# Start phase reworked: VectorE order fixed by hand across the norm statistics, gain copies, low-part subtractions and first query projections

A Trainium2 kernel in Tile, reviewed for correctness before it was run.

## The reference

~~~python
import jax, jax.numpy as jnp
from jax import lax
import numpy as np
D_MODEL = 2048
BATCH = 1
SEQ = 512
DEPTH = 1
DEC_BATCH = 8
DEC_SEQ = 4
PAST_LEN = 512
PAGE_SIZE = 128
N_META = 16
D_ATTN = D_MODEL // 2
HEAD_DIM = 128
N_HEADS = D_ATTN // HEAD_DIM
D_CONV = D_MODEL // 2
CONV_WIDTH = 3
Q_BLOCK = 128
RMS_EPS = 1e-6
SB_BIAS_INIT = -7.0
SPLIT_SIZES = (D_ATTN, D_ATTN, D_ATTN, D_ATTN, D_CONV, D_CONV, D_CONV, D_CONV, D_MODEL, D_MODEL)
IN_COLS = sum(SPLIT_SIZES)
kernel_name = "stickbreak_shortconv_parallel_hybrid_step"
def rmsnorm(x, g):
    xf = x.astype(jnp.float32)
    y = xf * lax.rsqrt(jnp.mean(xf * xf, axis=-1, keepdims=True) + RMS_EPS)
    return (y * g.astype(jnp.float32)).astype(x.dtype)
def split_offsets():
    return [int(v) for v in np.cumsum(SPLIT_SIZES)[:-1]]
def stick_breaking(q, k, v, q_pos, k_pos, b_sb):
    z = (jnp.einsum('bqhd,bkhd->bhqk', q, k).astype(jnp.float32) * (HEAD_DIM ** -0.5)
         + b_sb.astype(jnp.float32)[None, :, None, None])
    mask = k_pos[None, :] < q_pos[:, None]
    log_keep = jnp.where(mask, jax.nn.log_sigmoid(-z), 0.0)
    after = lax.cumsum(log_keep, axis=3, reverse=True) - log_keep
    attn = jnp.where(mask, jnp.exp(jax.nn.log_sigmoid(z) + after), 0.0)
    return jnp.einsum('bhqk,bkhd->bqhd', attn.astype(v.dtype), v)
def attend_prompt(q, k, v, b_sb):
    b, t = q.shape[0], q.shape[1]
    nqb = -(-t // Q_BLOCK)
    pad = nqb * Q_BLOCK - t
    qp = jnp.pad(q, ((0, 0), (0, pad), (0, 0), (0, 0)))
    qb = qp.reshape(b, nqb, Q_BLOCK, N_HEADS, HEAD_DIM).transpose(1, 0, 2, 3, 4)
    q_pos = jnp.arange(nqb * Q_BLOCK).reshape(nqb, Q_BLOCK)
    k_pos = jnp.arange(t)
    out = lax.map(lambda a: stick_breaking(a[0], k, v, a[1], k_pos, b_sb), (qb, q_pos))
    return out.transpose(1, 0, 2, 3, 4).reshape(b, nqb * Q_BLOCK, N_HEADS, HEAD_DIM)[:, :t]
def causal_conv(u_ext, w, b):
    length = u_ext.shape[1] - (CONV_WIDTH - 1)
    y = b
    for i in range(CONV_WIDTH):
        y = y + w[i] * u_ext[:, i:i + length]
    return y
def mixer_layer(x, conv_hist, attend, g_pre, w_in, b_sb, b_gate, w_conv, b_conv, w_pa, w_pc, w_out, g_post):
    bsz, t = x.shape[0], x.shape[1]
    h = rmsnorm(x, g_pre)
    q, k, v, ga, cb, cc, ch, gc, ma, mc = jnp.split(h @ w_in, split_offsets(), axis=-1)
    q = q.reshape(bsz, t, N_HEADS, HEAD_DIM)
    k = k.reshape(bsz, t, N_HEADS, HEAD_DIM)
    v = v.reshape(bsz, t, N_HEADS, HEAD_DIM)
    a = attend(q, k, v, b_sb).reshape(bsz, t, D_ATTN) * jax.nn.silu(ga)
    u = cc * ch
    u_ext = jnp.concatenate([conv_hist.astype(u.dtype), u], axis=1)
    c = cb * causal_conv(u_ext, w_conv, b_conv) * jax.nn.silu(gc)
    merged = (jax.nn.sigmoid(ma + b_gate[:D_MODEL]) * (a @ w_pa)
              + jax.nn.sigmoid(mc + b_gate[D_MODEL:]) * (c @ w_pc))
    y = x + rmsnorm(merged @ w_out, g_post)
    return y, k, v, u_ext[:, -(CONV_WIDTH - 1):]
def setup_inputs(seed: int = 0) -> dict:
    key = jax.random.key(seed)
    ks = jax.random.split(key, 20)
    n_pages = PAST_LEN // PAGE_SIZE
    n_used = DEC_BATCH * n_pages
    n_pool = n_used + (n_used + 3) // 4
    perm = jax.random.permutation(ks[0], n_pool)
    page_table = perm[:n_used].reshape(DEC_BATCH, n_pages).astype(jnp.int32)
    nrm = lambda k, s, sc: jax.random.normal(k, s, jnp.float32) * sc
    return {
        "x_prompt": nrm(ks[1], (BATCH, SEQ, D_MODEL), 1.0),
        "x_sample": nrm(ks[2], (DEC_BATCH, DEC_SEQ, D_MODEL), 1.0),
        "cache_k": nrm(ks[3], (DEPTH, n_pool, PAGE_SIZE, N_HEADS, HEAD_DIM), 1.0),
        "cache_v": nrm(ks[4], (DEPTH, n_pool, PAGE_SIZE, N_HEADS, HEAD_DIM), 1.0),
        "state_conv": nrm(ks[5], (DEPTH, DEC_BATCH, CONV_WIDTH - 1, D_CONV), 1.0),
        "page_table": page_table,
        "meta_tokens": nrm(ks[6], (N_META, D_MODEL), 1.0),
        "g_pre": 1.0 + nrm(ks[7], (DEPTH, D_MODEL), 0.02),
        "w_in": nrm(ks[8], (DEPTH, D_MODEL, IN_COLS), D_MODEL ** -0.5),
        "b_sb": SB_BIAS_INIT + nrm(ks[16], (DEPTH, N_HEADS), 0.1),
        "b_gate": nrm(ks[9], (DEPTH, 2 * D_MODEL), 0.02),
        "w_conv": nrm(ks[10], (DEPTH, CONV_WIDTH, D_CONV), CONV_WIDTH ** -0.5),
        "b_conv": nrm(ks[11], (DEPTH, D_CONV), 0.02),
        "w_pa": nrm(ks[12], (DEPTH, D_ATTN, D_MODEL), D_ATTN ** -0.5),
        "w_pc": nrm(ks[13], (DEPTH, D_CONV, D_MODEL), D_CONV ** -0.5),
        "w_out": nrm(ks[14], (DEPTH, D_MODEL, D_MODEL), D_MODEL ** -0.5),
        "g_post": 1.0 + nrm(ks[15], (DEPTH, D_MODEL), 0.02),
    }
def reference(x_prompt, x_sample, cache_k, cache_v, state_conv, page_table, meta_tokens,
              g_pre, w_in, b_sb, b_gate, w_conv, b_conv, w_pa, w_pc, w_out, g_post):
    bsz = x_prompt.shape[0]
    dec_b = x_sample.shape[0]
    meta = jnp.broadcast_to(meta_tokens[None].astype(x_prompt.dtype), (bsz, N_META, D_MODEL))
    xp = jnp.concatenate([meta, x_prompt], axis=1)
    xs = x_sample
    kp_l, vp_l, cp_l, ks_l, vs_l, cs_l = [], [], [], [], [], []
    for l in range(DEPTH):
        lw = (g_pre[l], w_in[l], b_sb[l], b_gate[l], w_conv[l], b_conv[l], w_pa[l], w_pc[l], w_out[l], g_post[l])
        zero_hist = jnp.zeros((bsz, CONV_WIDTH - 1, D_CONV), xp.dtype)
        xp, kp, vp, cp = mixer_layer(xp, zero_hist, attend_prompt, *lw)
        k_past = cache_k[l][page_table].reshape(dec_b, -1, N_HEADS, HEAD_DIM)
        v_past = cache_v[l][page_table].reshape(dec_b, -1, N_HEADS, HEAD_DIM)
        def attend_sample(q, k, v, bias, k_past=k_past, v_past=v_past):
            kf = jnp.concatenate([k_past.astype(k.dtype), k], axis=1)
            vf = jnp.concatenate([v_past.astype(v.dtype), v], axis=1)
            q_pos = k_past.shape[1] + jnp.arange(q.shape[1])
            k_pos = jnp.arange(kf.shape[1])
            return stick_breaking(q, kf, vf, q_pos, k_pos, bias)
        xs, ks_, vs_, cs_ = mixer_layer(xs, state_conv[l], attend_sample, *lw)
        kp_l.append(kp); vp_l.append(vp); cp_l.append(cp)
        ks_l.append(ks_); vs_l.append(vs_); cs_l.append(cs_)
    y_prompt = xp[:, N_META:]
    y_sample = xs
    return (y_prompt, y_sample, jnp.stack(kp_l), jnp.stack(vp_l), jnp.stack(cp_l),
            jnp.stack(ks_l), jnp.stack(vs_l), jnp.stack(cs_l))
_drawn_inputs = setup_inputs
def setup_inputs(seed=0):
    import zlib
    import numpy as np
    out = dict(_drawn_inputs(seed))
    spreads = {}
    factors = {'b_sb': 8.0, 'b_gate': 8.0, 'b_conv': 3.676, 'g_post': 3.875}
    for name, (base, spread) in spreads.items():
        noise = np.random.default_rng([zlib.crc32(name.encode()), seed]).standard_normal(out[name].shape)
        drawn = base * np.exp(spread * noise) if base else spread * noise
        out[name] = __import__('jax').numpy.asarray(drawn.astype(out[name].dtype))
    for name, factor in factors.items():
        out[name] = (out[name] * factor).astype(out[name].dtype)
    return out
~~~

## The kernel before

This version passed the check below.

Parts that the change does not touch are left out, as marked.

~~~python
from contextlib import ExitStack
import concourse.bass as bass
import concourse.tile as tile
from concourse import mybir
from concourse.masks import make_identity
from concourse._compat import with_exitstack
F32 = mybir.dt.float32
F32R = mybir.dt.float32r
I32 = mybir.dt.int32
AF = mybir.ActivationFunctionType
ALU = mybir.AluOpType
PSUM = bass.MemoryType.PSUM
DRAM = bass.MemoryType.DRAM
P = 128
D = 2048
KD = D // P
NMETA = 16
SEQ = 512
TP = NMETA + SEQ
DB, DT = 8, 4
TS = DB * DT
T = TP + TS
HC = 280
HM = NMETA // 2
ALL = ((0, HC), (HC, T))
QRY = ((HM, HC), (HC + HM, T))
TQ = T - NMETA
HQ = TQ // 2
HU = HQ + 2
PQ = SEQ
XT = ((((128, "p", 0),), ((0, 128, HM),)),
# ... lines 32 to 35 left out
H = 8
DA = 1024
NPG = 4
NPOOL = 40
EPS = 1e-6
DEC1 = 6
SCRATCH = 4096
FIRST = (2, 3, 4, 0, 1)
WARM = (8, 8)
NOW = 4
LNEXP = "natural_log_exp_and_others"
SCALE = P ** -0.5
GATE_Q, GATE_K, GATE_V, GATE_GA = 0, 1024, 2048, 3072
COL_CB, COL_CC, COL_CH, COL_GC, COL_MA, COL_MC = 4096, 5120, 6144, 7168, 8192, 10240
# ... lines 50 to 56 left out
):
# ... lines 58 to 67 left out
    const = ctx.enter_context(tc.tile_pool(name="const", bufs=1))
    dram = ctx.enter_context(tc.tile_pool(name="dram", bufs=1, space=DRAM))
    wraw = ctx.enter_context(tc.tile_pool(name="wraw", bufs=5))
    whl = ctx.enter_context(tc.tile_pool(name="whl", bufs=3))
    tok = ctx.enter_context(tc.tile_pool(name="tok", bufs=1))
    ps = ctx.enter_context(tc.tile_pool(name="ps", bufs=1, space=PSUM))
    def mm_ps():
        return ps.tile([P, 512], F32, tag="mm", name="mm", bufs=3)
    def z_ps():
        return ps.tile([P, 512], F32, tag="z", name="z", bufs=3)
    def o_ps():
        return ps.tile([P, 512], F32, tag="o", name="o", bufs=1)
    def t_ps():
        return ps.tile([P, 512], F32, tag="t", name="tp", bufs=1)
    qt_scr = dram.tile([H, P, TQ], F32, name="qt_scr")
    ident = const.tile([P, P], F32, name="ident")
    make_identity(nc, ident)
    eps_c = const.tile([P, 1], F32, name="eps_c")
    dve.memset(eps_c, EPS)
    zero_c = const.tile([P, 1], F32, name="zero_c")
    dve.memset(zero_c, 0.0)
    one_c = const.tile([P, 1], F32, name="one_c")
    dve.memset(one_c, 1.0)
    neg_one = const.tile([P, P], F32R, name="neg_one")
    dve.memset(neg_one.bitcast(F32), -1.0)
    neg_u = const.tile([P, P], F32R, name="neg_u")
    h_hi = tok.tile([P, KD, T], F32R, tag="A", name="h_hi")
    h_lo = tok.tile([P, KD, T], F32R, tag="B", name="h_lo")
    def load_x(xt, i):
        r = 0
        for n, src, r0 in XT[i][0]:
            nc.sync.dma_start(xt[r:r + n, :], {"p": xp, "m": meta_tokens, "s": xs}[src][r0:r0 + n, :])
            r += n
    def rstd_of(eng, out, ss, tmp, n, w=1):
        v, r, t = (tmp[:n, i * w:(i + 1) * w] for i in range(3))
        eng.tensor_scalar(out=v, in0=ss, scalar1=1.0 / D, scalar2=EPS, op0=ALU.mult, op1=ALU.add)
        act.activation(r, ss, AF.Ln, bias=eps_c[:n], scale=1.0 / D)
        act.activation(r, r, AF.Exp, scale=-0.5)
        eng.tensor_mul(t, r, r)
        eng.tensor_mul(t, t, v)
        eng.tensor_scalar(out=t, in0=t, scalar1=-0.5, scalar2=1.5, op0=ALU.mult, op1=ALU.add)
        eng.tensor_mul(out, r, t)
    stx = ExitStack()
    sp = stx.enter_context(tc.tile_pool(name="start", bufs=2))
    g_bc = sp.tile([P, D], F32, name="g_bc", bufs=1)
    tri = sp.tile([P, P], F32, name="tri", bufs=1)
    dve.memset(tri, -1.0)
    pool.affine_select(out=tri, in_=tri, pattern=[[-1, P]], compare_op=ALU.is_ge,
                       fill=0.0, base=0, channel_multiplier=1)
    dve.tensor_copy(neg_u, tri)
    act.preload_act_table_set(LNEXP)
    g_row = sp.tile([1, D], F32, name="g_row", bufs=1)
    act.dma_start(g_row, g_pre)
    one_row = sp.tile([1, P], F32, name="one_row", bufs=1)
    dve.memset(one_row, 1.0)
    def warm_up(n):
        pt = t_ps()
        for _ in range(n):
            tc.keep_in_program_order(pe.matmul(pt, lhsT=neg_one, rhs=neg_one.unsqueeze(1).broadcast_to([P, 4, P]),
                                               start=True, stop=True))
    warm_up(WARM[0])
    for c, mk in enumerate((mm_ps, mm_ps, mm_ps, z_ps)):
        pt = mk()
        tc.keep_in_program_order(pe.matmul(pt, lhsT=one_row, rhs=g_row[:, c * 512:(c + 1) * 512],
                                           start=True, stop=True))
        dve.tensor_copy(g_bc[:, c * 512:(c + 1) * 512], pt)
    start_ps = [z_ps, z_ps, o_ps, t_ps]
    warm_up(WARM[1])
    def norm_stats(i):
        n = sum(r[0] for r in XT[i][0])
        xt = sp.tile([P, D], F32, name="xt", bufs=3)[:n]
        load_x(xt, i)
        ss = sp.tile([P, 1], F32, name="ss", bufs=4)[:n]
        sq = sp.tile([P, D], F32, name="sq", bufs=1)[:n]
        rs = sp.tile([P, 1], F32, name="rs", bufs=4)[:n]
        tmp = sp.tile([P, 4], F32, name="rtmp", bufs=4)
        with tc.high_priority():
            act.activation(sq, xt, AF.Square, accum_out=ss)
            rstd_of(dve, rs, ss, tmp, n)
        return n, xt, rs
    def norm_half(i, c, n, xt, rs):
        hn = sp.tile([P, D // 2], F32, name="hn", bufs=4)[:n]
        cs = slice(c * 1024, (c + 1) * 1024)
        dve.scalar_tensor_tensor(out=hn, in0=xt[:, cs], scalar=rs, in1=g_bc[:n, cs],
                                 op0=ALU.mult, op1=ALU.mult)
        for kq in range(2):
            pt = start_ps[2 * c + kq]()
            pv = pt[:, :4 * n].rearrange("p (k t) -> p k t", t=n)
            for k in range(4):
                pe.transpose(out=pv[:, k, :], in_=hn[:, (4 * kq + k) * P:(4 * kq + k + 1) * P],
                             identity=ident[:n, :n])
            k0 = 8 * c + 4 * kq
            for r0, r1, t0 in XT[i][1]:
                dst = (slice(None), slice(k0, k0 + 4), slice(t0, t0 + r1 - r0))
                act.copy(h_hi[dst], pv[:, :, r0:r1])
                dve.tensor_sub(h_lo[dst], pv[:, :, r0:r1], h_hi.bitcast(F32)[dst])
    def weights(srcs, pools=None):
        units = []
        for s, pl in zip(srcs, pools or [whl] * len(srcs)):
            raw = wraw.tile([P, 8, P], F32, tag="raw", name="raw")
            nc.sync.dma_start(raw, s.rearrange("(k p) c -> p k c", p=P))
            hi = pl.tile([P, 8, P], F32R, tag="hi", name="whi")
            lo = pl.tile([P, 8, P], F32R, tag="lo", name="wlo")
            act.copy(hi, raw)
            dve.tensor_sub(lo, raw, hi.bitcast(F32))
            units.append((hi, lo))
        return units
    def gemm_into(outs, units, rhs, ranges):
        nk = 8 * len(units)
        for o, (t0, t1) in zip(outs, ranges):
            for k in range(nk):
                hi, lo = units[k // 8]
                whi, wlo = hi[:, k % 8, :], lo[:, k % 8, :]
                rh, rl = rhs(k)
                for n, (w, r) in enumerate(((whi, rh), (whi, rl), (wlo, rh))):
                    pe.matmul(o, lhsT=w, rhs=r[:, t0:t1],
                              start=(k == 0 and n == 0), stop=(k == nk - 1 and n == 2))
    def gemm(units, rhs, ranges):
        outs = [mm_ps()[:, :t1 - t0] for t0, t1 in ranges]
        gemm_into(outs, units, rhs, ranges)
        return outs
    def win_srcs(c):
        return [win[0:1024, c:c + P], win[1024:2048, c:c + P]]
    def h_rhs(k):
        return h_hi[:, k, :], h_lo[:, k, :]
    def proj(c, ranges):
        return gemm(weights(win_srcs(c)), h_rhs, ranges)
    def qparts(outs):
        return [(o, slice(i * HQ, (i + 1) * HQ)) for i, o in enumerate(outs)]
    def nparts(outs):
        a, b = outs
        return [(a[:, HM:HC], slice(NMETA, NMETA + HQ)), (b[:, HM:HC], slice(NMETA + HQ, T)),
                (a[:, 0:HM], slice(0, HM)), (b[:, 0:HM], slice(HM, NMETA))]
    START = ((HM, HM + 256), (HM + 256, T))
    q_o = {}
    def q_first(h, pools=None):
        ws = weights(win_srcs(GATE_Q + h * P), pools)
        o = mm_ps()[:, :256]
        gemm_into([o], ws, h_rhs, (START[0],))
        qf = sp.tile([P, 256], F32, name="qf", bufs=2)
        act.activation(qf, o, AF.Copy, scale=SCALE)
        pool.dma_start(qt_scr[h][:, 0:256], qf)
        return ws
    stats = [norm_stats(i) for i in (0, 1)]
    for c in range(2):
        for i in range(2):
            norm_half(i, c, *stats[i])
    for h in FIRST[:-2]:
        q_first(h)
    for i in (4, 2, 3):
        stats = norm_stats(i)
        for c in range(2):
            norm_half(i, c, *stats)
    kept = [q_first(FIRST[-2]), q_first(FIRST[-1], (whl, sp))]
    for h, ws in zip(FIRST[-2:], kept):
        q_o[h] = mm_ps()[:, :START[1][1] - START[1][0]]
        gemm_into([q_o[h]], ws, h_rhs, (START[1],))
    stx.close()
    bsb = const.tile([P, H], F32, name="bsb")
    bg = const.tile([P, 32], F32, name="bg")
    wcv = const.tile([P, 4, 8], F32, name="wcv")
    stc = const.tile([P, 8, 16], F32, name="stc")
    pt_i = const.tile([1, DB * NPG], I32, name="pt_i")
    pool.dma_start(bsb, b_sb.broadcast_to([P, H]))
    pool.dma_start(pt_i, page_table.rearrange("b p -> (b p)").unsqueeze(0))
    with tc.tile_pool(name="tbl", bufs=1) as tp:
        bg_n = tp.tile([32, P], F32, name="bg_n")
        pool.dma_start(bg_n, b_gate.rearrange("o (j p) -> (o j) p", p=P))
        wc_n = tp.tile([32, P], F32, name="wc_n")
        pool.dma_start(wc_n[0:24, :], w_conv.rearrange("o i (j p) -> (o i j) p", p=P))
        pool.dma_start(wc_n[24:32, :], b_conv.rearrange("o (j p) -> (o j) p", p=P))
        st_n = tp.tile([16, DA], F32, name="st_n")
# ... lines 240 to 249 left out
    sg_scr = dram.tile([H, P, TQ], F32, name="sg_scr")
    a_scr = dram.tile([NOW, P, PQ], F32, name="a_scr")
    k_scr = dram.tile([H, P, T], F32, name="k_scr")
    vn_scr = dram.tile([H, TP, P], F32, name="vn_scr")
    v_scr = dram.tile([TS, DA], F32, name="v_scr")
    c_scr = dram.tile([8, P, TQ], F32, name="c_scr")
    gate_scr = dram.tile([KD, P, 2, TQ], F32, name="gate_scr")
    q_scr = dram.tile([TS, DA], F32, name="q_scr")
    z_new = const.tile([TS, DB, H, DT], F32, name="z_new")
    sg_s = const.tile([P, H, TS], F32, name="sg_s")
    def softplus_parts(e, l, r, t, src, bias, neg_bias=None):
        act.activation(e, src, AF.Abs, bias=bias)
        act.activation(e, e, AF.Exp, scale=-1.0)
        act.activation(l, e, AF.Ln, bias=one_c[:e.shape[0]])
        act.activation(r, src, AF.Relu, bias=bias)
        dve.tensor_scalar(out=t, in0=e, scalar1=1.0, scalar2=-1.0, op0=ALU.add, op1=ALU.add)
        dve.tensor_sub(t, e, t)
        dve.tensor_add(r, r, l)
        dve.tensor_add(r, r, t)
    dctx, d3ctx, hctx, nctx = (ExitStack() for _ in range(4))
    dp = dctx.enter_context(tc.tile_pool(name="dec", bufs=1, side="right"))
    z_all = dp.tile([P, NPG, DB, H, DT], F32, name="z_all")
    hp = hctx.enter_context(tc.tile_pool(name="heads", bufs=2, side="right"))
    qs_all = hp.tile([P, H, TS], F32, name="qs_all", bufs=1)
    def split_evac(hi, lo, raw_hi, raw_lo, scale=None):
        if scale is None:
            act.copy(hi, raw_hi)
            dve.tensor_sub(lo, raw_lo, hi.bitcast(F32))
        else:
            act.activation(hi, raw_hi, AF.Copy, scale=scale)
            dve.scalar_tensor_tensor(out=lo, in0=raw_lo, scalar=scale, in1=hi.bitcast(F32),
                                     op0=ALU.mult, op1=ALU.subtract)
    def natural(raw, nat, nat_s):
        pt = t_ps()
        for st in range(4):
            pe.transpose(out=pt[:, st * P:(st + 1) * P], in_=raw[:, st * P:(st + 1) * P], identity=ident)
        act.copy(nat[:, 0:4, :].rearrange("p a b -> p (a b)"), pt)
        pt = t_ps()
        pe.transpose(out=pt[0:16, 0:P], in_=raw[:, 512:TP], identity=ident)
        pe.transpose(out=pt[0:TS, P:2 * P], in_=raw[:, TP:T], identity=ident)
        dve.tensor_copy(nat[0:16, 4, :], pt[0:16, 0:P])
        dve.tensor_copy(nat_s, pt[0:TS, P:2 * P])
    BLK = {}
# ... lines 293 to 295 left out
    GW = {"A": 512, "B": 416, "C": 416}
    GROUPS = ("B", "C", "A")
    def tiles_of(g):
        return [(st, *BLK[st][1:]) for st in BLK if BLK[st][0] == g]
    def q_proj(h):
        qr = hp.tile([P, TQ], F32, name="qr", bufs=2)
        q0 = 0
        if h in FIRST:
            o = q_o[h] if h in q_o else proj(GATE_Q + h * P, START[1:])[0]
            q0, n = 256, HQ - 256
            blocks = ((o[:, 0:n], slice(q0, HQ)), (o[:, n + HM:], slice(HQ, TQ)))
        else:
            blocks = qparts(proj(GATE_Q + h * P, QRY))
        for ob, s in blocks:
            act.activation(qr[:, s], ob, AF.Copy, scale=SCALE)
# ... lines 311 to 314 left out
        qn = hp.tile([TS, P], F32, name="qn", bufs=1)
        act.copy(qn, pt[0:TS, 0:P])
        pool.dma_start(q_scr[:, h * P:(h + 1) * P], qn)
    def outputs(dst, dst_s, h, nat, nat_s):
        pool.dma_start(dst[0, 0, 0:512, h, :].rearrange("(a p) d -> p a d", p=P), nat[:, 0:4, :])
        pool.dma_start(dst[0, 0, 512:TP, h, :], nat[0:16, 4, :])
        pool.dma_start(dst_s[0, :, :, h, :].rearrange("b t d -> (b t) d"), nat_s)
    def k_split(pl, kr):
        khi = pl.tile([P, T], F32R, name="khi")
        klo = pl.tile([P, T], F32R, name="klo")
        split_evac(khi, klo, kr, kr)
        return khi, klo
    def v_split(pl, vn):
        vhi = pl.tile([P, 5, P], F32R, name="vhi", bufs=1)
        vlo = pl.tile([P, 5, P], F32R, name="vlo", bufs=1)
# ... lines 330 to 332 left out
    def k_proj(h):
        o = proj(GATE_K + h * P, ALL)
        kr = hp.tile([P, T], F32, name="raw", bufs=2)
        for ob, s in nparts(o):
            act.copy(kr[:, s], ob)
        kn = hp.tile([P, 5, P], F32, name="nat", bufs=1)
        ks = hp.tile([TS, P], F32, name="ks", bufs=1)
        natural(kr, kn, ks)
        outputs(k_prompt, k_sample, h, kn, ks)
        zz = z_ps()[0:TS, 0:TS]
        pe.matmul(zz, lhsT=kr[:, TP:T], rhs=qs_all[:, h, :], start=True, stop=True)
        act.activation(z_new[:, :, h, :], zz.rearrange("p (b t) -> p b t", t=DT), AF.Identity,
                       bias=bsb[0:TS, h:h + 1])
        return kr
    def v_proj(h, pl=None):
        o = proj(GATE_V + h * P, ALL)
        vr = hp.tile([P, T], F32, name="raw", bufs=2)
        for ob, s in nparts(o):
            act.copy(vr[:, s], ob)
        vn = hp.tile([P, 5, P], F32, name="nat", bufs=1)
        vs = hp.tile([TS, P], F32, name="ks", bufs=1)
        natural(vr, vn, vs)
        outputs(v_prompt, v_sample, h, vn, vs)
        pool.dma_start(v_scr[:, h * P:(h + 1) * P], vs)
        if pl is None:
            pool.dma_start(vn_scr[h][0:512].rearrange("(a p) d -> p a d", p=P), vn[:, 0:4, :])
            pool.dma_start(vn_scr[h][512:TP], vn[0:16, 4, :])
            return None
        return v_split(pl, vn)
    def attend(pl, h, khi, klo, vhi, vlo, qr):
        qhi = pl.tile([P, T], F32R, name="qhi")
        qlo = pl.tile([P, T], F32R, name="qlo")
# ... lines 365 to 367 left out
        for g in GROUPS:
            zt = z_ps()[:, :GW[g]]
            for st, c0, n, ts, m in tiles_of(g):
# ... lines 371 to 373 left out
                for i, (l, r) in enumerate(((khi, qhi), (khi, qlo), (klo, qhi))):
                    pe.matmul(zt[:m, c0:c0 + n], lhsT=l[:, s0:s0 + m], rhs=r[:, ts:ts + n],
                              start=(c0 == 0 and i == 0), stop=(i == 2), skip_group_check=True)
            gt[g] = zt
        def tl(name, g, dt=F32):
            return pl.tile([P, GW[g]], dt, name=name + str(GW[g]), bufs=1 if g == "A" else 2)
# ... lines 380 to 386 left out
        for g in GROUPS:
            zt = gt[g]
            e, l, r, t = tl("e", g), tl("l", g), tl("r", g), tl("lo", g)
            softplus_parts(e, l, r, t, zt, b)
            mask(r, g)
            rhi, rlo = tl("hi", g, F32R), tl("lo", g, F32R)
            split_evac(rhi, rlo, r, r)
            for st, c0, n, ts, m in tiles_of(g):
                rs_[st] = r[:m, c0:c0 + n]
                sp_[st] = (rhi[:m, c0:c0 + n], rlo[:m, c0:c0 + n])
            if g == "C":
                for st in (3, 2, 1):
                    later = rs_[st + 1]
                    m, n = later.shape
                    n0 = rs_[st].shape[1]
                    dve.tensor_add(rs_[st][:m, n0 - n:], rs_[st][:m, n0 - n:], later)
                    if st == 3:
                        continue
                    gs, w = ("C", 416) if st == 2 else ("B", 400)
                    src = r if st == 2 else r_b
                    shi, slo = tl("l", gs, F32R), tl("e", gs, F32R)
                    split_evac(shi[:, :w], slo[:, :w], src[:, :w], src[:, :w])
# ... lines 409 to 416 left out
        for g in GROUPS:
            zt = gt[g]
            for st, c0, n, ts, m in tiles_of(g):
# ... lines 420 to 423 left out
                for i, (o, l, x) in enumerate(ops):
                    pe.matmul(o, lhsT=l, rhs=x, start=False, stop=(i == len(ops) - 1), skip_group_check=True)
        for g in GROUPS:
            zt = gt[g]
            A = tl("e", g)
            act.activation(A, zt, AF.Exp, bias=b)
            mask(A, g)
            ahi, alo = tl("hi", g, F32R), tl("lo", g, F32R)
            split_evac(ahi, alo, A, A)
            for st, c0, n, ts, m in tiles_of(g):
                for i, (l, x) in enumerate(((vhi, ahi), (vhi, alo), (vlo, ahi))):
                    pe.matmul(ot[:, ts - NMETA:ts - NMETA + n], lhsT=l[:m, st, :], rhs=x[:m, c0:c0 + n],
                              start=False, stop=(g == GROUPS[-1] and i == 2), skip_group_check=True)
        return ot
    def head_now(h):
        qr = hp.tile([P, TQ], F32, name="qr", bufs=2)[:, 0:PQ]
# ... lines 440 to 448 left out
        at = np_.tile([P, PQ], F32, name="at", bufs=1)
# ... lines 450 to 456 left out
    page_reg = {}
    def page_load(t, cache, b, pg, cs):
        i = b * NPG + pg
        if i not in page_reg:
            page_reg[i] = pool.value_load(pt_i[0:1, i:i + 1], min_val=0, max_val=NPOOL - 1)
        pool.dma_start(t, cache[bass.ds(page_reg[i], 1), :, cs].rearrange("o s c -> (o s) c"))
    def decode_steps():
        units = [(hf, b) for hf in range(2) for b in range(DB)]
        for said, part in (("part", units[:DEC1]), ("logits", units[DEC1:])):
            with tc.tile_pool(name="dec1", bufs=2, side="right") as d1:
                for hf, b in part:
                    cs = slice(hf * 512, (hf + 1) * 512)
                    qts = []
                    for i in range(2):
                        qt = d1.tile([P, 2, 512], F32, name="qb", bufs=3)
                        r0 = b * DT + 2 * i
                        pool.dma_start(qt, q_scr[r0:r0 + 2, cs].unsqueeze(0).broadcast_to([P, 2, 512]))
                        qts.append(qt)
                    for pg in range(NPG):
                        kt = d1.tile([P, 512], F32, name="kpage", bufs=3)
                        page_load(kt, kc, b, pg, cs)
                        for i, qt in enumerate(qts):
                            pr = d1.tile([P, 2, 512], F32, name="pr", bufs=2)
                            tc.keep_in_program_order(
                                dve.tensor_mul(pr, kt.unsqueeze(1).broadcast_to([P, 2, 512]), qt))
                            n = 2 if i == 0 else int(said == "logits" and pg % 2)
                            if n:
                                for t in range(n):
                                    for h in range(4):
                                        junk = d1.tile([P, P], F32, name="junk", bufs=1)
# ... lines 487 to 494 left out
        BHT = DB * H * DT
# ... lines 496 to 500 left out
        def mask_new(x):
            x3 = x.rearrange("p (b h t) -> p b h t", b=DB, h=H)
            pool.affine_select(out=x3, in_=x3, pattern=[[DT, DB], [0, H], [1, DT]], compare_op=ALU.is_gt,
                               fill=0.0, base=0, channel_multiplier=-1)
            pool.affine_select(out=x3, in_=x3, pattern=[[-DT, DB], [0, H], [0, DT]], compare_op=ALU.is_ge,
                               fill=0.0, base=0, channel_multiplier=1)
        with tc.tile_pool(name="dec2", bufs=1, side="right") as d2:
            def tl(name, n=1):
                return d2.tile([P, n * BHT], F32, name=name)
            e, l, r, t = tl("de", 4), tl("dl", 4), tl("dr", 4), tl("dt", 4)
            S = tl("dS")
            dve.tensor_copy(S.rearrange("p (b h t) -> p b h t", b=DB, h=H),
                            bsb.unsqueeze(1).unsqueeze(3).broadcast_to([P, DB, H, DT]))
            for pg in range(NPG):
                dve.tensor_add(flat(z_all[:, pg]), flat(z_all[:, pg]), S)
            tc.keep_in_program_order(act.preload_act_table_set(LNEXP))
            dve.memset(S, 0.0)
            rn = S[:TS]
# ... lines 519 to 521 left out
            pn = z_ps()[:TS, :BHT]
            pe.matmul(pn, lhsT=neg_u.bitcast(F32)[:TS, :TS], rhs=rn, start=True, stop=True)
            dve.tensor_add(zn, pn, zn)
            act.activation(zn, zn, AF.Exp)
            mask_new(zn)
            yield
            for pg in reversed(range(NPG)):
                rp = r[:, pg * BHT:(pg + 1) * BHT]
                pz = z_ps()[:, :BHT]
                pe.matmul(pz, lhsT=neg_u.bitcast(F32), rhs=rp, start=True, stop=False)
                pe.matmul(pz, lhsT=neg_one.bitcast(F32), rhs=S, start=False, stop=True)
                dve.tensor_add(flat(z_all[:, pg]), pz, flat(z_all[:, pg]))
                act.activation(flat(A_all[:, pg]), flat(z_all[:, pg]), AF.Exp)
                if pg > 0:
                    dve.tensor_add(S, S, rp)
        yield "weights"
        d3 = d3ctx.enter_context(tc.tile_pool(name="dec3", bufs=1, side="right"))
        An = zn.rearrange("p (b x) -> p b x", b=DB)
        vflat = d3.tile([TS, DA], F32, name="v_new")
        pool.dma_start(vflat, v_scr)
        for g in range(2):
            for hf in range(2):
                cs = slice(hf * 512, (hf + 1) * 512)
                po = t_ps()
                for pg in range(NPG + 1):
                    if pg < NPG:
                        vts = []
                        for j in range(4):
                            vt = d3.tile([P, 512], F32, name="vpage", bufs=8)
                            page_load(vt, vc, 4 * g + j, pg, cs)
                            vts.append(vt)
                        if g + hf + pg == 0:
                            yield "values"
                    for j in range(4):
                        bb = 4 * g + j
                        if pg < NPG:
                            lhs, rhs = A_all[:, pg, bb].rearrange("p h t -> p (h t)"), vts[j]
                        else:
                            lhs, rhs = An[:, bb, :], vflat[:, cs]
                        pe.matmul(po[32 * j:32 * (j + 1), :], lhsT=lhs, rhs=rhs, start=(pg == 0),
                                  stop=(pg == NPG), tile_position=(0, 32 * j), skip_group_check=True)
                    if pg < NPG:
                        yield
                ob = d3.tile([P, 512], F32, name="ob")
# ... lines 566 to 569 left out
                for hh in range(4):
                    h = 4 * hf + hh
                    src = pt[:, hh * P:(hh + 1) * P].rearrange("p (j h t) -> p j h t", h=H, t=DT)[:, :, h, :]
                    ss = slice(16 * g, 16 * (g + 1))
                    dve.tensor_mul(sg_s[:, h, ss].rearrange("p (j t) -> p j t", t=DT), src,
                                   sg_s[:, h, ss].rearrange("p (j t) -> p j t", t=DT))
                yield
    dec = decode_steps()
    dec_at = set()
    def dec_step(n=1, until="end"):
        for _ in range(n):
            if dec_at & {"end", until}:
                return
            dec_at.add(next(dec, "end"))
    n_group = [0]
    def dec_group():
        n = n_group[0] = n_group[0] + 1
        if n <= 29:
            dec_step(1 if 4 < n <= 20 else 1 + n % 2, "logits")
        elif n == 30:
            dec_step(64, "weights")
        else:
            dec_step(1)
    np_ = nctx.enter_context(tc.tile_pool(name="now", bufs=2))
    tc.keep_in_program_order(act.preload_act_table_set(LNEXP))
    for h in range(NOW):
        q_proj(h)
# ... lines 597 to 603 left out
    ttp = tctx.enter_context(tc.tile_pool(name="tt", bufs=1))
    t_hi = [ttp.tile([P, 8, HU], F32R, name=f"t_hi{i}") for i in range(3)]
    t_lo = [ttp.tile([P, 8, HU], F32R, name=f"t_lo{i}") for i in range(3)]
    h_f, l_f = h_hi.bitcast(F32), h_lo.bitcast(F32)
    def blk(x, i, j):
        return x[:, 8 * i:8 * i + 8, (j + 1) * HC - HU:(j + 1) * HC]
    def t_split(hi, lo, x):
        act.copy(hi, x)
        dve.tensor_sub(lo, x, hi.bitcast(F32))
    with tc.tile_pool(name="tsum", bufs=2, side="right") as tsp:
        r1 = tsp.tile([P, 8, HU], F32, name="r1", bufs=1)
        for c in range(0, 8, 2):
            def part(x, *ij):
                return (blk(x, *ij) if ij else x)[:, c:c + 2]
            r, x, y = part(r1), *(tsp.tile([P, 2, HU], F32, name=n) for n in "xy")
            dve.tensor_sub(r, part(h_f, 0, 0), part(h_f, 0, 1))
# ... lines 620 to 630 left out
        for c in range(0, 8, 2):
            t_split(blk(h_hi, 0, 1)[:, c:c + 2], blk(h_lo, 0, 1)[:, c:c + 2], r1[:, c:c + 2])
    hctx.close()
    def w_load(src):
        raw = wraw.tile([P, 8, P], F32, tag="raw", name="raw")
        nc.sync.dma_start(raw, src.rearrange("(k p) c -> p k c", p=P))
        return raw
    def w_split(x):
        hi = whl.tile([P, 8, P], F32R, tag="hi", name="whi")
        lo = whl.tile([P, 8, P], F32R, tag="lo", name="wlo")
        act.copy(hi, x)
        dve.tensor_sub(lo, x, hi.bitcast(F32))
        return hi, lo
    def gate_out(j, w, g):
        pool.dma_start(gate_scr[j][:, w, :], g)
    def gate_bias(j, w):
        return bg[:, KD * w + j:KD * w + j + 1]
    def pair(c, n):
# ... lines 649 to 651 left out
        def rb(i, j):
            return lambda k: (h_hi[:, 8 * i + k, slice(*hs[j])], h_lo[:, 8 * i + k, slice(*hs[j])])
        def rt(i):
            return lambda k: (t_hi[i][:, k, HU - n:HU], t_lo[i][:, k, HU - n:HU])
        def product(o, w, rhs, start, stop):
            hi, lo = w
            for k in range(8):
                rh, rl = rhs(k)
                for m, (l, r) in enumerate(((hi, rh), (hi, rl), (lo, rh))):
                    pe.matmul(o, lhsT=l[:, k, :], rhs=r, start=(start and k == 0 and m == 0),
                              stop=(stop and k == 7 and m == 2), skip_group_check=True)
        x, q, y = mm_ps()[:, :n], mm_ps()[:, :n], o_ps()[:, :n]
        s = sp2.tile([P, 8, P], F32, name="s")
        def tmp(name):
            return sp2.tile([P, HU], F32, name=name)[:, :n]
        product(x, w_split(w11), rb(0, 0), True, False)
        dve.tensor_add(s, w21, w22)
        product(q, w_split(s), rb(0, 1), True, False)
        act.activation(y, x, AF.Copy, scale=-1.0)
        dve.tensor_add(s, s, w11)
        product(y, w_split(s), rt(0), False, False)
        s5 = tmp("s5")
        act.copy(s5, q)
        product(x, w_split(w12), rb(1, 0), False, True)
        s2 = tmp("s2")
        act.copy(s2, y)
        yield 0, 0, x
        dve.tensor_add(w21, w21, w11)
        product(y, w_split(w21), rt(1), False, False)
        c22 = tmp("c")
        dve.tensor_sub(c22, y, s5)
        yield 1, 1, c22
        dve.tensor_add(s, s, w12)
        product(q, w_split(s), rb(1, 1), False, True)
        c12 = tmp("c")
        dve.tensor_sub(c12, q, s2)
        yield 0, 1, c12
        product(y, w_split(w22), rt(2), False, True)
        yield 1, 0, y
    gctx = ExitStack()
    gp = gctx.enter_context(tc.tile_pool(name="gates", bufs=2))
    sp2 = gctx.enter_context(tc.tile_pool(name="sums", bufs=1))
    UP, US = PQ + 2, DB * (DT + 2)
    def by_query(m, half):
        return slice(half * HQ, (half + 1) * HQ)
    def conv_pair(i):
        def cv(name):
            return [gp.tile([P, 2, HU], F32, tag=name, name=name, bufs=3) for _ in range(2)]
# ... lines 700 to 703 left out
        us_ = [gp.tile([P, UP + US], F32, name="u", bufs=2) for _ in range(2)]
        for m, half, b in pair(COL_CH + i * P, HU):
# ... lines 706 to 708 left out
            if half == 0:
                dve.tensor_mul(up[:, 2:HU], b[:, 2:HU], cc[m][:, 0, 2:HU])
            else:
                n = PQ - HQ
                dve.tensor_mul(up[:, 0:2], b[:, 0:2], cc[m][:, 1, 0:2])
# ... lines 714 to 718 left out
        for m in range(2):
# ... lines 720 to 723 left out
            y = gp.tile([P, 2, HU], F32, tag="cv", name="cv", bufs=3).rearrange("p a b -> p (a b)")[:, 0:TQ]
            for yv, uv, sl in ((y[:, 0:PQ], up, lambda q: (slice(None), slice(q, q + PQ))),
                               (y[:, PQ:TQ].rearrange("p (b t) -> p b t", t=DT), us,
                                lambda q: (slice(None), slice(None), slice(q, q + DT)))):
                dve.tensor_scalar(out=yv, in0=uv[sl(0)], scalar1=wcv[:, 0, ii:ii + 1],
                                  scalar2=wcv[:, 3, ii:ii + 1], op0=ALU.mult, op1=ALU.add)
                for q in (1, 2):
                    dve.scalar_tensor_tensor(out=yv, in0=uv[sl(q)], scalar=wcv[:, q, ii:ii + 1], in1=yv,
                                             op0=ALU.mult, op1=ALU.add)
            lt = gp.tile([P, 18], F32, name="lt", bufs=1)
            act.copy(lt[:, 0:2], up[:, PQ:PQ + 2])
# ... lines 735 to 737 left out
            ln = gp.tile([18, P], F32, name="ln", bufs=1)
            act.copy(ln, pt[0:18, 0:P])
            pool.dma_start(conv_prompt[0, 0, :, ii * P:(ii + 1) * P], ln[0:2, :])
            pool.dma_start(conv_sample.rearrange("o b r c -> (o b r) c")[:, ii * P:(ii + 1) * P], ln[2:18, :])
            ys.append(y)
        for m, half, b in pair(COL_GC + i * P, HQ):
            s = by_query(m, half)
# ... lines 745 to 753 left out
    def q_tile(name):
        return gp.tile([P, 2, HU], F32, tag="cv", name=name, bufs=3).rearrange("p a b -> p (a b)")[:, 0:TQ]
# ... lines 756 to 773 left out
    dec_step(64, "values")
    assert "values" in dec_at and "end" not in dec_at
    gctx.close()
    tctx.close()
    QH = ((0, HQ), (HQ, TQ))
    g3ctx, cctx, mctx = (ExitStack() for _ in range(3))
    g3 = g3ctx.enter_context(tc.tile_pool(name="g3", bufs=4))
    c_hl = tok.tile([P, KD, TQ], F32R, tag="A", name="c_hl")
    a_hl = tok.tile([P, KD, TQ], F32R, tag="B", name="a_hl")
    cp = cctx.enter_context(tc.tile_pool(name="later", bufs=1))
    for k in range(8):
        cr = g3.tile([P, 2, TQ], F32, tag="gt", name="cr")[:, 0, :]
# ... lines 786 to 790 left out
    def sg_load(h):
        sg = g3.tile([P, 2, TQ], F32, tag="gt", name="sg")
        nc.sync.dma_start(sg[:, 0, 0:PQ], sg_scr[h][:, 0:PQ])
        return sg
    def head_here(h):
        kr = cp.tile([P, T], F32, name="kr")
        nc.sync.dma_start(kr, k_scr[h])
        vn = cp.tile([P, 5, P], F32, name="vn")
        nc.sync.dma_start(vn[:, 0:4, :], vn_scr[h][0:512].rearrange("(a p) d -> p a d", p=P))
        nc.sync.dma_start(vn[0:16, 4, :], vn_scr[h][512:TP])
        qr = cp.tile([P, PQ], F32, name="qr")
# ... lines 802 to 804 left out
    HERE = {0: 4, 3: 5, 6: 6, 9: 7}
    for j in range(KD):
# ... lines 807 to 815 left out
        gt = g3.tile([P, 2, TQ], F32, tag="gt", name="gt")[:, 1, :]
# ... lines 817 to 826 left out
    mp = mctx.enter_context(tc.tile_pool(name="merged", bufs=1))
    m1 = tok.tile([P, KD, TQ], F32R, tag="A", name="m1")
    m2 = mp.tile([P, KD, TQ], F32R, name="m2")
    for j in range(KD):
        cs = slice(j * P, (j + 1) * P)
        gt = g3.tile([P, 2, TQ], F32, tag="gt", name="gt")
# ... lines 833 to 839 left out
    def region(pool_, tag, name):
        t = pool_.tile([P, KD, TQ], F32R, tag=tag, name=name).bitcast(F32).rearrange("p a b -> p (a b)")
# ... lines 842 to 845 left out
    def finish(op, og, x, ss, n, npool):
        s1 = op.tile([P, 1], F32, name="ss", bufs=2)[:n]
        rs = op.tile([P, 1], F32, name="rs", bufs=2)[:n]
        tmp = op.tile([P, 3], F32, name="rtmp", bufs=2)
# ... lines 850 to 852 left out
        for c in range(4):
# ... lines 854 to 857 left out
            else:
                t = op.tile([P, CW], F32, tag="gpt", name="scaled", bufs=2)[:n]
# ... lines 860 to 863 left out
    CW = 512
    SPLIT, R = 288, 96
    tc.keep_in_program_order(act.preload_act_table_set(LNEXP))
    with tc.tile_pool(name="outp", bufs=2) as op:
# ... lines 868 to 870 left out
        ssq = op.tile([P, 3, KD], F32, name="ssq", bufs=1)[:R]
        for j in range(KD):
            cs = slice(j * P, (j + 1) * P)
            gpt = op.tile([P, CW], F32, tag="gpt", name="gpt", bufs=2)[:R, :P]
# ... lines 875 to 879 left out
            orw = op.tile([P, SPLIT], F32, name="orw", bufs=2)
# ... lines 881 to 884 left out
            sq = g3.tile([P, 2, TQ], F32, tag="gt", name="sqa")[:R, 0, :P]
# ... lines 886 to 892 left out
        def out_weights(u, c):
            raw = wraw.tile([P, 2, CW], F32, tag="raw", name="raw")
            nc.sync.dma_start(raw, wout[2 * u * P:2 * (u + 1) * P, c * CW:(c + 1) * CW]
                              .rearrange("(k p) c -> p k c", p=P))
            hi = whl.tile([P, 2, CW], F32R, tag="hi", name="whi")
            lo = whl.tile([P, 2, CW], F32R, tag="lo", name="wlo")
# ... lines 899 to 902 left out
        PSB = ((mm_ps, mm_ps), (z_ps, z_ps), (mm_ps, z_ps), (o_ps, t_ps))
        ROWS = (SPLIT + P, SPLIT)
        og = [[], []]
        ssq = op.tile([P, 2, 4], F32, name="ssqb", bufs=1)
        for c in range(4):
            cs = slice(c * CW, (c + 1) * CW)
            gpt = op.tile([P, CW], F32, tag="gpt", name="gpt", bufs=2)
# ... lines 910 to 926 left out
            for i in range(2):
                sq = g3.tile([P, 2, TQ], F32, tag="gt", name="sqb")[:, 0, :CW]
# ... lines 929 to 941 left out
_INS = ["x_prompt", "x_sample", "cache_k", "cache_v", "state_conv", "page_table", "meta_tokens",
        "g_pre", "w_in", "b_sb", "b_gate", "w_conv", "b_conv", "w_pa", "w_pc", "w_out", "g_post"]
_OUTS = [(1, SEQ, D), (DB, DT, D), (1, 1, TP, H, P), (1, 1, TP, H, P), (1, 1, 2, DA),
         (1, DB, DT, H, P), (1, DB, DT, H, P), (1, DB, 2, DA)]
def kernel(**inputs):
# ... lines 947 to 951 left out
    for name in _INS:
        a = _np.ascontiguousarray(inputs[name])
        arrays[f"in_{name}"] = a
        args.append(nc.dram_tensor(f"in_{name}", a.shape, mybir.dt.from_np(a.dtype), kind="ExternalInput").ap())
    for i, shape in enumerate(_OUTS):
        args.append(nc.dram_tensor(f"out_{i}", shape, F32, kind="ExternalOutput").ap())
# ... lines 958 to 962 left out
~~~

## The change

The change hand-schedules VectorE work in the start phase. The Newton step of the rstd, the copies of `g_bc`, the `h_lo` subtractions and the weights' `lo` subtractions become deferred closures or list entries. They are then issued through `tc.keep_in_program_order` in a chosen interleaving. Weight loads are split from the query products (`q_load` and `q_first`), so that TensorE gets its first projections early while VectorE works only on what is needed next.

~~~diff
--- before.py
+++ after.py
@@ -97,17 +97,21 @@
         r = 0
         for n, src, r0 in XT[i][0]:
             nc.sync.dma_start(xt[r:r + n, :], {"p": xp, "m": meta_tokens, "s": xs}[src][r0:r0 + n, :])
             r += n
-    def rstd_of(eng, out, ss, tmp, n, w=1):
+    def rstd_of(eng, out, ss, tmp, n, w=1, later=False):
         v, r, t = (tmp[:n, i * w:(i + 1) * w] for i in range(3))
         eng.tensor_scalar(out=v, in0=ss, scalar1=1.0 / D, scalar2=EPS, op0=ALU.mult, op1=ALU.add)
         act.activation(r, ss, AF.Ln, bias=eps_c[:n], scale=1.0 / D)
         act.activation(r, r, AF.Exp, scale=-0.5)
-        eng.tensor_mul(t, r, r)
-        eng.tensor_mul(t, t, v)
-        eng.tensor_scalar(out=t, in0=t, scalar1=-0.5, scalar2=1.5, op0=ALU.mult, op1=ALU.add)
-        eng.tensor_mul(out, r, t)
+        def newton(pin=lambda ins: ins):
+            pin(eng.tensor_mul(t, r, r))
+            pin(eng.tensor_mul(t, t, v))
+            pin(eng.tensor_scalar(out=t, in0=t, scalar1=-0.5, scalar2=1.5, op0=ALU.mult, op1=ALU.add))
+            pin(eng.tensor_mul(out, r, t))
+        if not later:
+            newton()
+        return newton
     stx = ExitStack()
     sp = stx.enter_context(tc.tile_pool(name="start", bufs=2))
     g_bc = sp.tile([P, D], F32, name="g_bc", bufs=1)
     tri = sp.tile([P, P], F32, name="tri", bufs=1)
@@ -125,32 +129,38 @@
         for _ in range(n):
             tc.keep_in_program_order(pe.matmul(pt, lhsT=neg_one, rhs=neg_one.unsqueeze(1).broadcast_to([P, 4, P]),
                                                start=True, stop=True))
     warm_up(WARM[0])
+    g_ps = []
     for c, mk in enumerate((mm_ps, mm_ps, mm_ps, z_ps)):
         pt = mk()
         tc.keep_in_program_order(pe.matmul(pt, lhsT=one_row, rhs=g_row[:, c * 512:(c + 1) * 512],
                                            start=True, stop=True))
-        dve.tensor_copy(g_bc[:, c * 512:(c + 1) * 512], pt)
+        g_ps.append(pt)
+    def g_copy(c):
+        pin(dve.tensor_copy(g_bc[:, c * 512:(c + 1) * 512], g_ps[c]))
     start_ps = [z_ps, z_ps, o_ps, t_ps]
     warm_up(WARM[1])
+    pin = tc.keep_in_program_order
     def norm_stats(i):
         n = sum(r[0] for r in XT[i][0])
         xt = sp.tile([P, D], F32, name="xt", bufs=3)[:n]
         load_x(xt, i)
-        ss = sp.tile([P, 1], F32, name="ss", bufs=4)[:n]
+        ss = sp.tile([P, 1], F32, name="ss", bufs=5)[:n]
         sq = sp.tile([P, D], F32, name="sq", bufs=1)[:n]
-        rs = sp.tile([P, 1], F32, name="rs", bufs=4)[:n]
-        tmp = sp.tile([P, 4], F32, name="rtmp", bufs=4)
+        rs = sp.tile([P, 1], F32, name="rs", bufs=5)[:n]
+        tmp = sp.tile([P, 4], F32, name="rtmp", bufs=5)
         with tc.high_priority():
             act.activation(sq, xt, AF.Square, accum_out=ss)
-            rstd_of(dve, rs, ss, tmp, n)
-        return n, xt, rs
-    def norm_half(i, c, n, xt, rs):
+            newton = rstd_of(dve, rs, ss, tmp, n, later=True)
+        return (i, n, xt, rs), newton
+    def norm_half(c, x):
+        i, n, xt, rs = x
         hn = sp.tile([P, D // 2], F32, name="hn", bufs=4)[:n]
         cs = slice(c * 1024, (c + 1) * 1024)
-        dve.scalar_tensor_tensor(out=hn, in0=xt[:, cs], scalar=rs, in1=g_bc[:n, cs],
-                                 op0=ALU.mult, op1=ALU.mult)
+        pin(dve.scalar_tensor_tensor(out=hn, in0=xt[:, cs], scalar=rs, in1=g_bc[:n, cs],
+                                     op0=ALU.mult, op1=ALU.mult))
+        low = []
         for kq in range(2):
             pt = start_ps[2 * c + kq]()
             pv = pt[:, :4 * n].rearrange("p (k t) -> p k t", t=n)
             for k in range(4):
@@ -159,18 +169,25 @@
             k0 = 8 * c + 4 * kq
             for r0, r1, t0 in XT[i][1]:
                 dst = (slice(None), slice(k0, k0 + 4), slice(t0, t0 + r1 - r0))
                 act.copy(h_hi[dst], pv[:, :, r0:r1])
-                dve.tensor_sub(h_lo[dst], pv[:, :, r0:r1], h_hi.bitcast(F32)[dst])
-    def weights(srcs, pools=None):
+                low.append((h_lo[dst], pv[:, :, r0:r1], h_hi.bitcast(F32)[dst]))
+        def lows():
+            for x in low:
+                pin(dve.tensor_sub(*x))
+        return lows
+    def weights(srcs, pools=None, later=None):
         units = []
         for s, pl in zip(srcs, pools or [whl] * len(srcs)):
             raw = wraw.tile([P, 8, P], F32, tag="raw", name="raw")
             nc.sync.dma_start(raw, s.rearrange("(k p) c -> p k c", p=P))
             hi = pl.tile([P, 8, P], F32R, tag="hi", name="whi")
             lo = pl.tile([P, 8, P], F32R, tag="lo", name="wlo")
             act.copy(hi, raw)
-            dve.tensor_sub(lo, raw, hi.bitcast(F32))
+            if later is None:
+                dve.tensor_sub(lo, raw, hi.bitcast(F32))
+            else:
+                later.append((lo, raw, hi.bitcast(F32)))
             units.append((hi, lo))
         return units
     def gemm_into(outs, units, rhs, ranges):
         nk = 8 * len(units)
@@ -199,27 +216,69 @@
         return [(a[:, HM:HC], slice(NMETA, NMETA + HQ)), (b[:, HM:HC], slice(NMETA + HQ, T)),
                 (a[:, 0:HM], slice(0, HM)), (b[:, 0:HM], slice(HM, NMETA))]
     START = ((HM, HM + 256), (HM + 256, T))
     q_o = {}
-    def q_first(h, pools=None):
-        ws = weights(win_srcs(GATE_Q + h * P), pools)
+    w_low = []
+    def low(n=1):
+        for _ in range(n):
+            pin(dve.tensor_sub(*w_low.pop(0)))
+    def q_load(h, pools=None):
+        return weights(win_srcs(GATE_Q + h * P), pools, w_low)
+    def q_first(h, ws):
         o = mm_ps()[:, :256]
         gemm_into([o], ws, h_rhs, (START[0],))
         qf = sp.tile([P, 256], F32, name="qf", bufs=2)
         act.activation(qf, o, AF.Copy, scale=SCALE)
         pool.dma_start(qt_scr[h][:, 0:256], qf)
-        return ws
-    stats = [norm_stats(i) for i in (0, 1)]
-    for c in range(2):
-        for i in range(2):
-            norm_half(i, c, *stats[i])
-    for h in FIRST[:-2]:
-        q_first(h)
-    for i in (4, 2, 3):
-        stats = norm_stats(i)
-        for c in range(2):
-            norm_half(i, c, *stats)
-    kept = [q_first(FIRST[-2]), q_first(FIRST[-1], (whl, sp))]
+    x0, newton0 = norm_stats(0)
+    x1, newton1 = norm_stats(1)
+    wa = q_load(FIRST[0])
+    g_copy(0), g_copy(1)
+    newton0(pin)
+    l00 = norm_half(0, x0)
+    g_copy(2), g_copy(3)
+    l01 = norm_half(1, x0)
+    newton1(pin)
+    l10 = norm_half(0, x1)
+    l00()
+    low()
+    l10()
+    x4, newton4 = norm_stats(4)
+    wb = q_load(FIRST[1])
+    q_first(FIRST[0], wa)
+    l11 = norm_half(1, x1)
+    l01()
+    low()
+    l11()
+    x2, newton2 = norm_stats(2)
+    low()
+    newton4(pin)
+    l40 = norm_half(0, x4)
+    l41 = norm_half(1, x4)
+    q_first(FIRST[1], wb)
+    l40(), l41()
+    wc = q_load(FIRST[2])
+    x3, newton3 = norm_stats(3)
+    low()
+    newton2(pin)
+    l20 = norm_half(0, x2)
+    low()
+    l21 = norm_half(1, x2)
+    q_first(FIRST[2], wc)
+    l20()
+    low()
+    l21()
+    kept = [q_load(FIRST[3])]
+    newton3(pin)
+    l30 = norm_half(0, x3)
+    low()
+    l31 = norm_half(1, x3)
+    q_first(FIRST[3], kept[0])
+    low()
+    l30(), l31()
+    kept.append(q_load(FIRST[4], (whl, sp)))
+    low(2)
+    q_first(FIRST[4], kept[1])
     for h, ws in zip(FIRST[-2:], kept):
         q_o[h] = mm_ps()[:, :START[1][1] - START[1][0]]
         gemm_into([q_o[h]], ws, h_rhs, (START[1],))
     stx.close()
~~~

## The check

The check is the build for the chip, then a run in the instruction-level simulator with its race detector on. The run must end, and the outputs must be finite and agree with the reference within bounds. The ways it can end:

A. it passes
B. a data race: two accesses to the same memory (SBUF, PSUM or DRAM) that nothing orders, a PSUM bank conflict among them
C. a semaphore race: a wait that different increments can meet, or an increment or clear that is not ordered with a wait and can change what the wait sees
D. deadlock or hang: instructions wait on each other for ever, whether the build finds the cycle, the simulator stops, or the run times out
E. NaN or inf turns up in an output or on the way
F. wrong values: finite, but they differ from the reference by more than the check allows
G. a read of memory that was never written or still holds another tile's data, or an access out of bounds
H. the build refuses the kernel: no space, an operand or instruction that the hardware rules do not allow, or a check of the builder such as low-precision accumulation
I. the chip stops the program with an error

## The review, before the run

Order of risk: deferred writes against their readers, then slots and banks, then the rest.

**Weight low parts.** `weights(..., later)` no longer writes `lo`. It appends to `w_low`, and only `low()` issues the `tensor_sub`. Each `q_load` appends two entries, and `gemm_into` reads both units (`units[k // 8]`, k = 0..15, with `wlo` in the third product). Two `low()` calls per head must therefore be traced before its `q_first`. Cumulative counts:
- `q_first(FIRST[0], wa)`: 1 done, 2 needed.
- `q_first(FIRST[1], wb)`: 3 done, 4 needed.
- `q_first(FIRST[2], wc)`: 5 done, 6 needed.
- `q_first(FIRST[3], kept[0])`: 7 done, 8 needed.
- `q_first(FIRST[4], kept[1])`: 10 done, 10 needed.

The total of ten matches the list, and `pop(0)` never underflows. However, the first four products read unit 1's `wlo` when no write to that tile has been traced. Dependencies come from the access history in program order, so the later `tensor_sub` becomes a write-after-read behind the matmul. It does not feed the matmul. That tile also gets its slot at its first write, so the matmul names a tile that has no slot yet.

**h_hi and h_lo.** `q_first` multiplies columns START[0] = (8, 264) for all 16 k. `XT[0]` places prompt rows 0..127 at columns 8..135. Before `q_first(FIRST[0], wa)` the trace has `l00()` and `l10()`, which cover only k = 0..7 of `h_lo`. `l01()` comes after it, so `h_lo[:, 8:16, 8:136]` is unwritten.

`l11 = norm_half(1, x1)` also comes after it. The `act.copy` into `h_hi` for k = 8..15 of tile 1 (columns 136..263 by the layout) is therefore later too. The first offending matmul is k = 8, n = 0, on `h_hi`. This is the first use of `h_hi` and `h_lo`, so those bytes have never been written. Nothing pins or delays these matmuls to the later writes.

For heads 1 to 3, `h_hi` and `h_lo` are complete in START[0]. Their late `l40()`, `l20()` and `l30()` touch other columns, so only `wlo` is missing there.

**Banks and slots, apart from that.**
- z has 3 slots. `g_ps[3]` and `l00`'s two tiles fill them. `g_copy(3)` frees one, and `l10`'s second tile waits for `l00()`, whose subtractions do not depend on `l10`. No cycle.
- o and t have one slot each. `l11`'s tiles wait for `l01()`, which stands ahead of `l11()` in the pinned chain. Safe.
- mm: three gain tiles are freed by `g_copy(0..2)` before the products need slots.
- `whl` has 3 slots. `kept[0]` holds two and the last head takes one from `whl` and one from `sp`. It fits.
- `wraw` has 5 slots. The sixth load waits for the first `low()`, which does not depend on it.
- `xt` at 3, `hn` at 4, and `ss`, `rs`, `rtmp` at 5 are enough for five row tiles. `sq` is scratch.

**Pinned VectorE chain.** `newton0(pin)` precedes its `scalar_tensor_tensor`, and `g_copy(0), g_copy(1)` precede the c = 0 half. `pin` is bound before any closure calls it. The local `low = []` in `norm_half` does not clash with `low()`.

**Numerics.** The Newton arithmetic, the split and the products are unchanged. Other `rstd_of` callers keep the immediate form through `later=False`.

**Least trust.** `q_first(FIRST[0], wa)` deserves the least, since it stands before `l11 = norm_half(1, x1)`, `l01()` and the second `low()`. Finite correct queries cannot result. The remaining doubt is the form of the failure: a refused unwritten read, NaN from unfilled SBUF, or the build stopping on a tile read before it has a slot.

A 2%, B 3%, C 1%, D 17%, E 15%, F 3%, G 45%, H 13%, I 1%
Forecast: G

## The result

The version read memory that it had not written, or went out of bounds.

~~~text
RuntimeError: Attempt to read data for sbuf tensor h_hi_87 (id: 12) accessed memory that's partially uninitialized
~~~

## The repair

A later version passed the same check. Against the failing version:

~~~diff
--- before.py
+++ after.py
@@ -157,25 +157,27 @@
         i, n, xt, rs = x
         hn = sp.tile([P, D // 2], F32, name="hn", bufs=4)[:n]
         cs = slice(c * 1024, (c + 1) * 1024)
         pin(dve.scalar_tensor_tensor(out=hn, in0=xt[:, cs], scalar=rs, in1=g_bc[:n, cs],
                                      op0=ALU.mult, op1=ALU.mult))
         low = []
         for kq in range(2):
             pt = start_ps[2 * c + kq]()
             pv = pt[:, :4 * n].rearrange("p (k t) -> p k t", t=n)
-            for k in range(4):
-                pe.transpose(out=pv[:, k, :], in_=hn[:, (4 * kq + k) * P:(4 * kq + k + 1) * P],
-                             identity=ident[:n, :n])
+            with tc.high_priority():
+                for k in range(4):
+                    pe.transpose(out=pv[:, k, :], in_=hn[:, (4 * kq + k) * P:(4 * kq + k + 1) * P],
+                                 identity=ident[:n, :n])
             k0 = 8 * c + 4 * kq
             for r0, r1, t0 in XT[i][1]:
                 dst = (slice(None), slice(k0, k0 + 4), slice(t0, t0 + r1 - r0))
-                act.copy(h_hi[dst], pv[:, :, r0:r1])
+                with tc.high_priority():
+                    act.copy(h_hi[dst], pv[:, :, r0:r1])
                 low.append((h_lo[dst], pv[:, :, r0:r1], h_hi.bitcast(F32)[dst]))
         def lows():
             for x in low:
                 pin(dve.tensor_sub(*x))
         return lows
     def weights(srcs, pools=None, later=None):
         units = []
         for s, pl in zip(srcs, pools or [whl] * len(srcs)):
             raw = wraw.tile([P, 8, P], F32, tag="raw", name="raw")
@@ -225,62 +227,64 @@
         return weights(win_srcs(GATE_Q + h * P), pools, w_low)
     def q_first(h, ws):
         o = mm_ps()[:, :256]
         gemm_into([o], ws, h_rhs, (START[0],))
         qf = sp.tile([P, 256], F32, name="qf", bufs=2)
         act.activation(qf, o, AF.Copy, scale=SCALE)
         pool.dma_start(qt_scr[h][:, 0:256], qf)
     x0, newton0 = norm_stats(0)
     x1, newton1 = norm_stats(1)
-    wa = q_load(FIRST[0])
+    ws = q_load(FIRST[0])
     g_copy(0), g_copy(1)
     newton0(pin)
     l00 = norm_half(0, x0)
     g_copy(2), g_copy(3)
     l01 = norm_half(1, x0)
     newton1(pin)
     l10 = norm_half(0, x1)
     l00()
     low()
     l10()
-    x4, newton4 = norm_stats(4)
-    wb = q_load(FIRST[1])
-    q_first(FIRST[0], wa)
     l11 = norm_half(1, x1)
     l01()
     low()
     l11()
+    x4, newton4 = norm_stats(4)
+    q_first(FIRST[0], ws)
+    ws = q_load(FIRST[1])
     x2, newton2 = norm_stats(2)
     low()
     newton4(pin)
     l40 = norm_half(0, x4)
+    low()
     l41 = norm_half(1, x4)
-    q_first(FIRST[1], wb)
-    l40(), l41()
-    wc = q_load(FIRST[2])
+    l40()
+    q_first(FIRST[1], ws)
+    ws = q_load(FIRST[2])
     x3, newton3 = norm_stats(3)
-    low()
     newton2(pin)
     l20 = norm_half(0, x2)
+    l41()
     low()
     l21 = norm_half(1, x2)
-    q_first(FIRST[2], wc)
     l20()
     low()
     l21()
+    q_first(FIRST[2], ws)
     kept = [q_load(FIRST[3])]
     newton3(pin)
     l30 = norm_half(0, x3)
     low()
     l31 = norm_half(1, x3)
+    l30()
+    low()
+    l31()
     q_first(FIRST[3], kept[0])
-    low()
-    l30(), l31()
     kept.append(q_load(FIRST[4], (whl, sp)))
     low(2)
     q_first(FIRST[4], kept[1])
     for h, ws in zip(FIRST[-2:], kept):
         q_o[h] = mm_ps()[:, :START[1][1] - START[1][0]]
         gemm_into([q_o[h]], ws, h_rhs, (START[1],))
     stx.close()
     bsb = const.tile([P, H], F32, name="bsb")
     bg = const.tile([P, 32], F32, name="bg")
~~~

## Which parts matter

Each of these was run through the same check:

- only the part of the repair at lines 166 to 168 (from `for k in range(4):`) of the failing version: read memory that it had not written, or went out of bounds, as before
- only the part of the repair at lines 172 to 172 (from `act.copy(h_hi[dst], pv[:, :, r0:r1])`) of the failing version: read memory that it had not written, or went out of bounds, as before
- the repair without its part at lines 166 to 168 (from `for k in range(4):`) of the failing version: passed the check
- the repair without its part at lines 172 to 172 (from `act.copy(h_hi[dst], pv[:, :, r0:r1])`) of the failing version: passed the check
- the repair without its part at lines 270 to 277 (from `kept = [q_load(FIRST[3])]`) of the failing version: read memory that it had not written, or went out of bounds ("RuntimeError: Attempt to read data for sbuf tensor wlo_486 (id: 76) accessed memory that's potentially conflicting with /   - wlo_419 (line 186, id: 60)")

## Why

The change splits each producer from its consumer by hand and then places some consumers ahead of their producers. In the failing version `q_first(FIRST[0], wa)` stands before `l11 = norm_half(1, x1)`, `l01()`, the second `low()` and `l11()`.

`q_first` calls `gemm_into` over START[0], which is columns 8 to 263, for k = 0 to 15. `norm_half(1, ...)` writes `h_hi` for k = 8 to 15. `XT[0]` puts row tile 0 at columns 8 to 135. The earlier version ran its first three products after tiles 0 and 1 only, and passed, so those two tiles cover START[0].

At the first `q_first`, `norm_half(1, x0)` has been traced and `norm_half(1, x1)` has not. For k = 0 to 7 every operand is written: `h_hi` by both c = 0 halves, `h_lo` by `l00()` and `l10()`, and unit 0's `wlo` by the first `low()`. At k = 8, n = 0 the matmul reads `h_hi[:, 8, 8:264]`. Columns 8 to 135 hold data and 136 to 263 do not. That is the message: `h_hi_87` "partially uninitialized".

Dependencies come from the access history as traced. The later `act.copy` into `h_hi` therefore becomes a write that waits for the matmul, and the matmul does not wait for the copy. `keep_in_program_order` on the VectorE work does not change that.

Further operands of this product are also unwritten: `h_lo` for k = 8 to 15, and unit 1's `wlo`. The missing second `low()` recurs. The failing version has done 3, 5 and 7 of the 4, 6 and 8 needed when heads `FIRST[1]`, `FIRST[2]` and `FIRST[3]` are multiplied.

The repair moves calls. `l11`, `l01()`, the second `low()` and `l11()` now precede `q_first(FIRST[0], ws)`. The `low()` counts before the five products become 2, 4, 6, 8 and 10, each exactly what is needed. This restores the true dependencies, so it is a cure and not a way to silence the check.

The runs of parts agree:
- Each of the two `tc.high_priority()` parts alone leaves the fault as before, and the repair passes without either one. Neither causes the cure, and neither is needed singly. Dropping both together was not run.
- Without lines 270 to 277, the `h_hi` message is gone and a `wlo` message appears. By the counts, the only unwritten `lo` in that order is the second unit of `kept[0]`: `q_first(FIRST[3], kept[0])` then follows seven `low()` calls of eight. The refused read is therefore of a tile not yet written, whose bytes still belong to an earlier `wlo`. The reordering for the fourth head is thus a separate cure, and this run shows that its part is needed. That the reordering for the first head is needed follows from the traced order; the repair without it was not run.

The moves around `FIRST[1]` and `FIRST[2]` were not isolated. The counts say that leaving either `low()` late would fail in the same way (not run). The left-out part also contained the new `q_first(FIRST[2], ws)` line. The `wlo` reading holds even so.

## On a chip

Yes: the code's traced order lets the matmuls run before the copies and subtractions that fill `h_hi`, `h_lo` and `wlo`, so a chip would multiply whatever bytes lie there and store wrong queries, with no error expected. This rests on the code and on the Trainium skill's architecture page, which says that engines run in parallel and synchronise only through semaphores; it was not run on a chip.

## The review in hindsight

The forecast was right, and the deciding step was exact: "The first offending matmul is k = 8, n = 0, on `h_hi`". It came from listing what had been traced before `q_first(FIRST[0], wa)` against the sixteen k slices and the columns of START[0]. The cumulative `low()` counts also found the separate fault at `kept[0]`, which the run without lines 270 to 277 confirmed.

The result lowers the weight due to "the matmul names a tile that has no slot yet", a step that followed from the slot rule. It kept a build deadlock or refusal alive at 17% and 13%. The failing version got past the build to a simulator read, and the later `wlo` message shows that an unwritten tile can have an address that overlaps an earlier tile.

## What to carry to other kernels

When a change turns an immediate write into a closure or a list entry to be issued later, count for each consumer how many deferred writes have been issued before it in code order, and compare that with how many it reads. Dependencies tracked from traced order make a late producer wait for its early reader, so the order of the calls is the data dependency. Pinning program order or raising priority does not repair it. Check every consumer separately: here, a run with the earlier consumers mended and a later one left as it was still stopped at an unwritten read.
